# A change to a kernel

A Trainium2 kernel in Tile. Each change is traced through the code before it is run; then its result is given, and at the end why.

## The inputs

From the reference program:

~~~python
D_MODEL = 1024
BATCH = 1
SEQ = 4096
DEPTH = 1
DEC_BATCH = 1
DEC_SEQ = 32
PAST_LEN = 1024
CHUNK = 64
D_CONV = 512
CONV_A_WIDTH = 3
N_HEADS_GDN = 4
HEAD_DIM = 128
D_GDN = N_HEADS_GDN * HEAD_DIM
D_QKV = 3 * D_GDN
CONV_QKV_WIDTH = 4
D_MIX = D_CONV + D_GDN
PROJ_SIZES = (D_CONV, D_CONV, D_CONV, D_CONV, D_QKV, D_GDN, N_HEADS_GDN, N_HEADS_GDN)
D_PROJ = 4 * D_CONV + D_QKV + D_GDN + 2 * N_HEADS_GDN
RMS_EPS = 1e-6
L2_EPS = 1e-6
kernel_name = "hybrid_shortconv_gated_deltanet_stream_step"
_drawn_inputs = setup_inputs
def setup_inputs(seed: int = 0) -> dict:
    key = jax.random.key(seed)
    ks = jax.random.split(key, 16)
    f32 = jnp.float32
    x_prompt = jax.random.normal(ks[0], (BATCH, SEQ, D_MODEL), f32)
    x_sample = jax.random.normal(ks[1], (DEC_BATCH, DEC_SEQ, D_MODEL), f32)
    cache_conv_a = jax.random.normal(ks[2], (DEPTH, DEC_BATCH, CONV_A_WIDTH - 1, D_CONV), f32)
    cache_conv_qkv = jax.random.normal(ks[3], (DEPTH, DEC_BATCH, CONV_QKV_WIDTH - 1, D_QKV), f32)
    state_gdn = 0.1 * jax.random.normal(ks[4], (DEPTH, DEC_BATCH, N_HEADS_GDN, HEAD_DIM, HEAD_DIM), f32)
    ln_pre = 1.0 + 0.01 * jax.random.normal(ks[5], (DEPTH, D_MODEL), f32)
    w_in = jax.random.normal(ks[6], (DEPTH, D_MODEL, D_PROJ), f32) * D_MODEL ** -0.5
    conv_a_w = jax.random.normal(ks[7], (DEPTH, CONV_A_WIDTH, D_CONV), f32) * CONV_A_WIDTH ** -0.5
    conv_qkv_w = jax.random.normal(ks[8], (DEPTH, CONV_QKV_WIDTH, D_QKV), f32) * CONV_QKV_WIDTH ** -0.5
    a_log = jnp.log(jax.random.uniform(ks[9], (DEPTH, N_HEADS_GDN), f32, 1.0, 16.0))
    dt_bias = 0.1 * jax.random.normal(ks[10], (DEPTH, N_HEADS_GDN), f32)
    gdn_norm_w = 1.0 + 0.01 * jax.random.normal(ks[11], (DEPTH, HEAD_DIM), f32)
    w_out = jax.random.normal(ks[12], (DEPTH, D_MIX, D_MODEL), f32) * D_MIX ** -0.5
    ln_post = 1.0 + 0.01 * jax.random.normal(ks[13], (DEPTH, D_MODEL), f32)
    return {"x_prompt": x_prompt, "x_sample": x_sample,
            "cache_conv_a": cache_conv_a, "cache_conv_qkv": cache_conv_qkv, "state_gdn": state_gdn,
            "ln_pre": ln_pre, "w_in": w_in, "conv_a_w": conv_a_w, "conv_qkv_w": conv_qkv_w,
            "a_log": a_log, "dt_bias": dt_bias, "gdn_norm_w": gdn_norm_w,
            "w_out": w_out, "ln_post": ln_post}
def setup_inputs(seed=0):
    import zlib
    import numpy as np
    out = dict(_drawn_inputs(seed))
    spreads = {}
    factors = {'state_gdn': 25.52,
     'ln_pre': 3.383,
     'dt_bias': 4.901,
     'gdn_norm_w': 64.0,
     'ln_post': 42.063,
     'cache_conv_a': 4.179,
     'cache_conv_qkv': 3.889}
    for name, (base, spread) in spreads.items():
        noise = np.random.default_rng([zlib.crc32(name.encode()), seed]).standard_normal(out[name].shape)
        drawn = base * np.exp(spread * noise) if base else spread * noise
        out[name] = __import__('jax').numpy.asarray(drawn.astype(out[name].dtype))
    for name, factor in factors.items():
        out[name] = (out[name] * factor).astype(out[name].dtype)
    return out
~~~

## The kernel

This version passes the check below.

~~~python
import math
from contextlib import ExitStack
import concourse.bass as bass
import concourse.tile as tile
from concourse import mybir
from concourse._compat import with_exitstack
from concourse.masks import make_identity
F16 = mybir.dt.float16
BF16 = mybir.dt.bfloat16
F32 = mybir.dt.float32
I32 = mybir.dt.int32
AF = mybir.ActivationFunctionType
ALU = mybir.AluOpType
PSUM = bass.MemoryType.PSUM
DRAM = bass.MemoryType.DRAM
P = 128
D = 1024
KT = D // P
NH = 4
NB1 = 256
NB2 = 512
EPS = 1e-6
HS = 10
WS = 14
EXP_MASK = 0x7F800000
BIT = 1 << 23
def bc(ap, axis, n):
    shape = list(ap.shape)
    shape.insert(axis, n)
    return ap.unsqueeze(axis).to_broadcast(shape)
@with_exitstack
def hybrid_kernel(
    ctx: ExitStack,
    tc: tile.TileContext,
    x_prompt, x_sample, cache_conv_a, cache_conv_qkv, state_gdn, ln_pre, w_in,
    conv_a_w, conv_qkv_w, a_log, dt_bias, gdn_norm_w, w_out, ln_post,
    y_prompt, y_sample, nca_p, ncq_p, ngd_p, nca_s, ncq_s, ngd_s,
):
    nc = tc.nc
    V, G, A, T = nc.vector, nc.gpsimd, nc.scalar, nc.tensor
    SEQ = x_prompt.shape[1]
    NS = x_sample.shape[1]
    dma = nc.sync.dma_start
    x_p, x_s = x_prompt[0], x_sample[0]
    w_in, w_out = w_in[0], w_out[0]
    cp = ctx.enter_context(tc.tile_pool(name="cp", bufs=1))
    wp = ctx.enter_context(tc.tile_pool(name="wp", bufs=1))
    dp = ctx.enter_context(tc.tile_pool(name="dp", bufs=1, space=DRAM))
    def const(shape, dtype, name):
        return cp.tile(shape, dtype, tag=name, name=name)
    ident = const([P, P], F32, "ident")
    make_identity(nc, ident)
    tri = const([P, P], BF16, "tri")
    G.memset(tri, 1.0)
    G.affine_select(out=tri, in_=tri, pattern=[[1, P]], compare_op=ALU.is_ge, fill=0.0,
                    base=0, channel_multiplier=-1)
    rev = const([P, P], BF16, "rev")
    V.tensor_scalar(rev, tri, -1.0, 1.0, ALU.mult, ALU.add)
    hm = const([P, 1], F32, "hm")
    V.memset(hm[0:64], 1.0)
    V.memset(hm[64:128], 0.0)
    ctr = const([P, P + 1], BF16, "ctr")
    V.tensor_scalar(ctr[:, 0:P], tri, hm, None, ALU.subtract)
    V.tensor_scalar(ctr[:, P:P + 1], hm, -1.0, None, ALU.mult)
    ctr_s = const([NS, NS + 1], BF16, "ctrs")
    V.memset(ctr_s, 0.0)
    V.tensor_copy(ctr_s[:, 0:NS], tri[0:NS, 0:NS])
    ones16 = const([P, P], BF16, "ones16")
    V.memset(ones16, 1.0)
    one1 = const([1, 1], F32, "one1")
    V.memset(one1, 1.0)
    mneg = const([P, P], F32, "mneg")
    G.memset(mneg, 0.0)
    G.affine_select(out=mneg, in_=mneg, pattern=[[1, P]], compare_op=ALU.is_ge, fill=-1e4,
                    base=0, channel_multiplier=-1)
    lnp = const([P, KT], F32, "lnp")
    dma(lnp, ln_pre[0].rearrange("(k p) -> p k", p=P))
    nea = const([P, NH], F32, "nea")
    dma(nea, a_log[0:1, :].to_broadcast([P, NH]))
    A.activation(nea, nea, AF.Exp)
    V.tensor_scalar(nea, nea, -1.0, None, ALU.mult)
    dtb = const([P, NH], F32, "dtb")
    dma(dtb, dt_bias[0:1, :].to_broadcast([P, NH]))
    gwc = const([P, 1], F32, "gwc")
    dma(gwc, gdn_norm_w[0].rearrange("(p o) -> p o", o=1))
    usc = const([P, 32], F32, "usc")
    ug = const([P, 8], F32, "ug")
    cw = const([P, 4, 12], F32, "cw")
    ca = const([P, 3, 4], F32, "ca")
    def rsqrt(x, y, t):
        V.tensor_scalar(t.bitcast(I32), x.bitcast(I32), 1, None, ALU.logical_shift_right)
        V.tensor_scalar(y.bitcast(I32), t.bitcast(I32), -1, float(0x5F3759DF), ALU.mult, ALU.add)
        for _ in range(3):
            V.tensor_tensor(t, y, y, ALU.mult)
            V.scalar_tensor_tensor(t, t, -0.5, x, ALU.mult, ALU.mult)
            V.scalar_tensor_tensor(y, t, 1.5, y, ALU.add, ALU.mult)
    NB2P = SEQ // NB2
    hTd = [dp.tile([P, 2, KT, NB2], F16, tag=f"hTd{i}", name=f"hTd{i}") for i in range(NB2P)]
    hTd_s = dp.tile([P, 2, KT, NS], F16, tag="hTds", name="hTds")
    mgd = [dp.tile([P, NH, NB2], F32, tag=f"mgd{i}", name=f"mgd{i}") for i in range(NB2P)]
    mgd_s = dp.tile([P, NH, NS], F32, tag="mgds", name="mgds")
    wad = [dp.tile([P, 2, KT, P], F16, tag=f"wad{i}", name=f"wad{i}") for i in range(16)]
    blocks1 = [dict(s=1, n=NS, o=0, C=NS, first=True, last=True, id="s")]
    for i in range(SEQ // NB1):
        blocks1.append(dict(s=0, n=NB1, o=i * NB1, C=P, first=i == 0, last=i == SEQ // NB1 - 1, id=str(i)))
    blocks2 = [dict(s=1, n=NS, o=0, first=True, last=True, id="s")]
    for i in range(NB2P):
        blocks2.append(dict(s=0, n=NB2, o=i * NB2, first=i == 0, last=i == NB2P - 1, id=str(i)))
    def w_tile(slot, ct):
        hi = wp.tile([P, KT, P], F16, tag=f"wh{slot}", name=f"wh_{ct}")
        lo = wp.tile([P, KT, P], F16, tag=f"wl{slot}", name=f"wl_{ct}")
        return hi, lo
    W = {}
    wg = wp.tile([P, KT, 16], F16, tag="wg", name="wg")
    pp = ctx.enter_context(tc.tile_pool(name="pp", bufs=2, space=PSUM))
    def bank(tag, shape, nm):
        return pp.tile(shape, F32, tag=tag, bufs=1 if tag in "om" else 2, name=f"{tag}{nm}")
    early = ExitStack()
    late = ExitStack()
    pl = late.enter_context(tc.tile_pool(name="pl", bufs=1, side="right"))
    pe = early.enter_context(tc.tile_pool(name="pe", bufs=1, side="left"))
    def te(shape, dtype, tag, bufs=1, nm=""):
        return pe.tile(shape, dtype, tag=tag, bufs=bufs, name=f"{tag}{nm}")
    def tl(shape, dtype, tag, bufs=1, nm=""):
        return pl.tile(shape, dtype, tag=tag, bufs=bufs, name=f"{tag}{nm}")
    def prep(ct, hi, lo, c0, n, uout=None, urow_out=None):
        w = te([P, D], F32, "xt", 3, f"w{ct}").rearrange("p (k c) -> p k c", k=KT)[:, :, :n]
        dma(w, w_in[:, c0:c0 + n].rearrange("(k p) c -> p k c", p=P))
        V.tensor_tensor(w, w, bc(lnp, 2, n), ALU.mult)
        ab = te([P, D], BF16, "jb", 1, f"w{ct}").rearrange("p (k c) -> p k c", k=KT)[:, :, :n]
        A.activation(ab, w, AF.Abs)
        L = bank("g", [P, P], f"L{ct}")[:, :n]
        for k in range(KT):
            T.matmul(L, ones16, ab[:, k, :], start=k == 0, stop=k == KT - 1)
        e = te([P, P], I32, "we", 1, f"_{ct}")[:, :n]
        V.tensor_scalar(e.bitcast(F32), L, 2.0 ** -100, None, ALU.max)
        V.tensor_scalar(e, e, EXP_MASK, None, ALU.bitwise_and)
        s = te([P, P], I32, "wsc", 1, f"_{ct}")[:, :n]
        V.tensor_scalar(s, e, -1, float((254 + WS) * BIT), ALU.mult, ALU.add)
        V.tensor_tensor(w, w, bc(s.bitcast(F32), 1, KT), ALU.mult)
        A.activation(hi, w, AF.Copy)
        G.tensor_tensor(lo, w, hi, ALU.subtract)
        if urow_out is not None:
            V.tensor_scalar(urow_out.bitcast(I32), e, 1, float(-(WS + HS) * BIT), ALU.mult, ALU.add)
        else:
            u = te([1, P], I32, "wu", 1, f"_{ct}")
            V.tensor_scalar(u, e[0:1, :], 1, float(-(WS + HS) * BIT), ALU.mult, ALU.add)
            up = bank("g", [P, 1], f"u{ct}")
            T.matmul(up, u.bitcast(F32), one1, start=True, stop=True)
            V.tensor_copy(uout, up)
    order = {"exp": None, "silu": None}
    def queued(kind, fn):
        other = order["silu" if kind == "exp" else "exp"]
        if other is not None:
            with tc.issue_after(other):
                i = fn()
        else:
            i = fn()
        order[kind] = getattr(i, "ins", i)
    def xprep(b):
        n = b["n"]
        sfx = "s" if b["s"] else ""
        hi = te([P, KT, NS if b["s"] else NB1], F16, "hhi" + sfx, 1 if b["s"] else 2, b["id"])
        lo = te([P, KT, NS if b["s"] else NB1], F16, "hlo" + sfx, 1 if b["s"] else 2, b["id"])
        src = x_s if b["s"] else x_p
        for t0 in range(0, n, P):
            m = min(P, n - t0)
            nm = f"{b['id']}_{t0}"
            xt = te([P, D], F32, "xt", 3, nm)
            dma(xt[:m], src[b["o"] + t0:b["o"] + t0 + m, :])
            jb = te([P, D], BF16, "jb", 1, nm)
            ss = te([P, 3], F32, "xss", 2, nm)[:m]
            A.activation(jb[:m], xt[:m], AF.Square, accum_out=ss[:, 0:1])
            V.tensor_scalar(ss[:, 0:1], ss[:, 0:1], 2.0 ** (-2 * HS) / D, EPS * 2.0 ** (-2 * HS), ALU.mult, ALU.add)
            rsqrt(ss[:, 0:1], ss[:, 1:2], ss[:, 2:3])
            A.activation(xt[:m], xt[:m], AF.Copy, scale=ss[:, 1:2])
            for q in range(2):
                tp = bank("g", [P, 4, P], f"x{nm}_{q}")
                for k in range(4):
                    T.transpose(tp[:, k, :m], xt[:m, (4 * q + k) * P:(4 * q + k + 1) * P], ident[:m, :m])
                A.activation(hi[:, 4 * q:4 * q + 4, t0:t0 + m], tp[:, :, :m], AF.Copy)
                V.tensor_tensor(lo[:, 4 * q:4 * q + 4, t0:t0 + m], tp[:, :, :m],
                                hi[:, 4 * q:4 * q + 4, t0:t0 + m], ALU.subtract)
        if b["s"]:
            dma(hTd_s[:, 0], hi)
            dma(hTd_s[:, 1], lo)
        else:
            dst, o = hTd[b["o"] // NB2], b["o"] % NB2
            dma(dst[:, 0, :, o:o + n], hi)
            dma(dst[:, 1, :, o:o + n], lo)
        b["hi"], b["lo"] = hi, lo
    def gates(b):
        C = b["C"]
        nch = b["nch"] = b["n"] // C
        nr = nch * NH
        hi, lo = b["hi"], b["lo"]
        nm = b["id"]
        def small(shape, tag, dtype=F32, bufs=2):
            return (tl if tag in ("E3", "bl", "bls") else te)(shape, dtype, tag, bufs, nm)
        gp = bank("g", [P, 2, 16], f"gate{nm}")[:C, :nch]
        for c in range(nch):
            for k in range(KT):
                T.matmul(gp[:, c, :], hi[:, k, c * C:(c + 1) * C], wg[:, k, :], start=k == 0, stop=False)
            for k in range(KT):
                T.matmul(gp[:, c, 0:8], lo[:, k, c * C:(c + 1) * C], wg[:, k, 0:8], start=False, stop=k == KT - 1)
        g16 = small([P, 2, 16], "g16")[:C, :nch]
        V.tensor_copy(g16, gp)
        z = small([P, 2, 8], "gz")[:C, :nch]
        V.tensor_tensor(z, g16[:, :, 0:8], g16[:, :, 8:16], ALU.add)
        V.tensor_tensor(z, z, bc(ug[:C], 1, nch), ALU.mult)
        V.tensor_tensor(z[:, :, 0:4], z[:, :, 0:4], bc(dtb[:C], 1, nch), ALU.add)
        ex = small([P, 2, 8], "gex")[:C, :nch]
        V.scalar_tensor_tensor(ex[:, :, 0:4], z[:, :, 0:4], -1.0, z[:, :, 0:4], ALU.mult, ALU.min)
        V.tensor_scalar(ex[:, :, 4:8], z[:, :, 4:8], -1.0, None, ALU.mult)
        queued("exp", lambda: A.activation(ex, ex, AF.Exp))
        u = small([P, 2, 8], "gu")[:C, :nch]
        V.tensor_scalar(u, ex, 1.0, None, ALU.add)
        sp = small([P, 2, 4], "gsp")[:C, :nch]
        queued("exp", lambda: A.activation(sp, u[:, :, 0:4], AF.Ln))
        ru = small([P, 2, 8], "ru")[:C, :nch]
        V.reciprocal(ru, u)
        beta = small([P, 2, NH], "beta")[:C, :nch]
        V.tensor_copy(beta, ru[:, :, 4:8])
        V.scalar_tensor_tensor(u[:, :, 0:4], u[:, :, 0:4], 1.0, ex[:, :, 0:4], ALU.subtract, ALU.subtract)
        V.tensor_tensor(u[:, :, 0:4], u[:, :, 0:4], ru[:, :, 0:4], ALU.mult)
        V.tensor_tensor(sp, sp, u[:, :, 0:4], ALU.subtract)
        V.scalar_tensor_tensor(sp, z[:, :, 0:4], 0.0, sp, ALU.max, ALU.add)
        V.tensor_tensor(sp, sp, bc(nea[:C], 1, nch), ALU.mult)
        spf = sp.rearrange("p c h -> p (c h)")
        g3 = small([P, 3, 8], "g3", BF16)[:C, :, :nr]
        V.tensor_copy(g3[:, 0], spf)
        V.tensor_tensor(spf, spf, g3[:, 0], ALU.subtract)
        V.tensor_copy(g3[:, 1], spf)
        V.tensor_tensor(g3[:, 2], spf, g3[:, 1], ALU.subtract)
        cm = ctr if C == P else ctr_s
        cs = bank("g", [P, 512], f"cs{nm}")
        pc = cs[:C, 0:9 * nr].rearrange("p (t a e) -> p t a e", t=3, a=3)
        for t, m in enumerate((rev[:C, :C], tri[:C, :C], cm[:C, :C])):
            T.matmul(pc[:, t], m, g3, start=True, stop=True)
        prow = cs[:nr, 128:128 + C + 1]
        for a in range(3):
            T.matmul(prow, g3[:, a, :], cm[:C, :C + 1], start=a == 0, stop=a == 2)
        T.transpose(cs[:nr, 288:288 + C], beta.rearrange("p c h -> p (c h)"), ident[:C, :C])
        E3 = small([P, 4, 8], "E3", bufs=3)[:, :, :nr]
        V.tensor_reduce(E3[:C, 1:4], pc.rearrange("p t a e -> p t e a"), axis=mybir.AxisListType.X, op=ALU.add)
        row = small([8, P + 1], "row", bufs=1)[:nr, :C + 1]
        V.tensor_copy(row, prow)
        brow = small([8, P], "brow", bufs=1)[:nr, :C]
        V.tensor_copy(brow, cs[:nr, 288:288 + C])
        nb = C // 32
        gd = dp.tile([8, P + 1], F32, tag="gd", bufs=2, name=f"gd{nm}")[:nr, :C + 1]
        dma(gd, row)
        bd = dp.tile([8, P], F32, tag="bd", bufs=2, name=f"bd{nm}")[:nr, :C]
        dma(bd, brow)
        sfx = "s" if b["s"] else ""
        bl = small([P, 32], "bl" + sfx, bufs=1)
        if nr * nb < 32:
            V.memset(bl, 0.0)
        for g in range(4):
            dma(bl[32 * g:32 * g + nr * nb], bd.rearrange("r (b i) -> r b i", i=32))
        b["bl"] = bl
        b["gd"], b["E3"] = gd, E3
        E3v = E3.rearrange("p t (c h) -> p t c h", h=NH)
        b["egl"], b["ed"], b["e1"], b["beta"] = E3v[:, 0], E3v[:C, 1], E3v[:C, 2], beta
    def decays(b):
        C, nch, E3 = b["C"], b["nch"], b["E3"]
        nr = nch * NH
        sfx = "s" if b["s"] else ""
        gB = te([P, nr, C + 1], F32, "gB" + sfx, 1, b["id"])
        dma(gB, b["gd"].unsqueeze(0).to_broadcast([P, nr, C + 1]))
        V.tensor_tensor(E3[:, 0], gB[:, :, C - 1], gB[:, :, C], ALU.subtract)
        def exps():
            if C < P:
                A.activation(E3[:, 0], E3[:, 0], AF.Exp)
                return A.activation(E3[:C, 1:3], E3[:C, 1:3], AF.Exp)
            return A.activation(E3[:, 0:3], E3[:, 0:3], AF.Exp)
        queued("exp", exps)
        E = gB[:C, :, :C]
        for c in range(nch):
            for i in range(c * NH, (c + 1) * NH):
                V.scalar_tensor_tensor(E[:, i], E[:, i], E3[:C, 3, i:i + 1], mneg[:C, :C], ALU.subtract, ALU.min)
            queued("exp", lambda: A.activation(E[:, c * NH:(c + 1) * NH], E[:, c * NH:(c + 1) * NH], AF.Exp))
        b["E"] = E
    def proj(b, cts, nm):
        n = b["n"]
        pt = bank("pj", [P, 2, NB1], f"{b['id']}_{nm}")
        for i, ct in enumerate(cts):
            wh, wl = W[ct]
            for k in range(KT):
                T.matmul(pt[:, i, :n], wh[:, k, :], b["hi"][:, k, :n], start=k == 0, stop=False)
                T.matmul(pt[:, i, :n], wh[:, k, :], b["lo"][:, k, :n], start=False, stop=False)
                T.matmul(pt[:, i, :n], wl[:, k, :], b["hi"][:, k, :n], start=False, stop=k == KT - 1)
        return pt
    def qkv_pair(b, c0, dst):
        n = b["n"]
        pt = proj(b, (16 + c0, 17 + c0), f"c{c0}")
        u = te([P, 2, 3 + NB1], F32, "u", 2, f"{b['id']}_{c0}")
        V.tensor_copy(u[:, :, 0:3], b["hist"][:, c0:c0 + 2, :])
        A.activation(u[:, :, 3:3 + n], pt[:, :, :n], AF.Copy)
        V.tensor_copy(b["hist_new"][:, c0:c0 + 2, :], u[:, :, n:n + 3])
        for i in range(2):
            d = dst[:, i]
            V.tensor_scalar(d, u[:, i, 0:n], cw[:, 0, c0 + i:c0 + i + 1], None, ALU.mult)
            for j in range(1, 4):
                V.scalar_tensor_tensor(d, u[:, i, j:j + n], cw[:, j, c0 + i:c0 + i + 1], d, ALU.mult, ALU.add)
        queued("silu", lambda: A.activation(dst, dst, AF.Silu))
    def z_pair(b, c0):
        n = b["n"]
        pt = proj(b, (28 + c0, 29 + c0), f"z{c0}")
        for i in range(2):
            queued("silu", lambda: A.activation(b["zg"][:, c0 + i, :n], pt[:, i, :n], AF.Silu,
                                                scale=usc[:, 28 + c0 + i:29 + c0 + i]))
    def stage1(b, c):
        C = b["C"]
        qk = b["qk"]
        sl = slice(c * C, (c + 1) * C)
        ss = b["ss"]
        nm = f"{b['id']}_{c}"
        jk = te([P, P], BF16, "jk", 2, nm)
        for x in range(2):
            tp = bank("g", [P, NH, P], f"t{x}{nm}")
            for h in range(NH):
                T.transpose(tp[:C, h, :], qk[:, h, x, sl], ident)
            for h in range(NH):
                A.activation(jk[:C], tp[:C, h, :], AF.Square, accum_out=ss[:, c, x, h:h + 1])
            if x == 0:
                kd = tl([P, NH, P], F32, "kd", 4, nm)[:C]
                V.tensor_tensor(kd, tp[:C], bc(b["ed"][:, c], 2, P), ALU.mult)
                b["kd"].append(kd)
        M = tl([P, NH, P], F32, "M", 4, nm)[:C, :, :C]
        at = tl([P, NH, P], F32, "at", 4, nm)[:C]
        E = b["E"][:, c * NH:(c + 1) * NH]
        for g in range(2):
            gq = bank("g", [P, 2, 2, P], f"q{g}{nm}")[:C, :, :, :C]
            for h in range(2):
                T.matmul(gq[:, h], qk[:, 2 * g + h, 0, sl], qk[:, 2 * g + h, :, sl], start=True, stop=True)
            V.tensor_tensor(M[:, 2 * g:2 * g + 2], gq[:, :, 0], E[:, 2 * g:2 * g + 2], ALU.mult)
            V.tensor_tensor(at[:, 2 * g:2 * g + 2, :C], gq[:, :, 1], E[:, 2 * g:2 * g + 2], ALU.mult)
        b["M"].append(M)
        b["at"].append(at)
        for q in range(C // 32):
            s = slice(32 * q, 32 * q + 32)
            dma(b["lad"][c, :, q].rearrange("h j i -> j h i"), M[s, :, s])
    def rnorms(b):
        C, nch = b["C"], b["nch"]
        r = te([P, 2, 2, NH], F32, "r", 2, b["id"])[:C, :nch]
        rf = r.rearrange("p c x h -> p (c x h)")
        rt = te([P, 2, 2, NH], F32, "rt", 2, b["id"])[:C, :nch].rearrange("p c x h -> p (c x h)")
        sf = b["ss"].rearrange("p c x h -> p (c x h)")
        V.tensor_scalar(sf, sf, EPS, None, ALU.add)
        rsqrt(sf, rf, rt)
        sm = tl([P, 5, 2, NH], F32, "sm", 3, b["id"])[:C, :, :nch]
        rk, rq = r[:, :, 0], r[:, :, 1]
        br, nb_, nbe, cc, c2 = (sm[:, i] for i in range(5))
        V.tensor_tensor(br, b["beta"], rk, ALU.mult)
        V.scalar_tensor_tensor(nb_, br, -1.0, rk, ALU.mult, ALU.mult)
        V.tensor_tensor(nbe, nb_, b["e1"], ALU.mult)
        V.tensor_scalar(cc, rq, P ** -0.5, None, ALU.mult)
        V.scalar_tensor_tensor(c2, cc, 1.0 / P, cc, ALU.mult, ALU.mult)
        b.update(br=br, nb_=nb_, nbe=nbe, cc=cc, c2=c2)
    def subst(b):
        nb = b["C"] // 32
        nl = b["nch"] * NH * nb
        la = tl([P, 32, 32], F32, "la", 1, b["id"])
        lt = tl([P, 32, 8], F32, "lt", 1, b["id"])
        if nl < 32:
            G.memset(la, 0.0)
        for g in range(4):
            dma(la[32 * g:32 * g + nl], b["lad"].rearrange("c h q j i -> (c h q) j i"))
        rl = tl([P, 32], F32, "rl", 1, b["id"])
        V.tensor_scalar(rl, la.rearrange("p a b -> p (a b)")[:, ::33], EPS, None, ALU.add)
        V.reciprocal(rl, rl)
        V.tensor_tensor(rl, rl, b["bl"], ALU.mult)
        G.memset(lt, 0.0)
        for g in range(4):
            G.memset(lt.rearrange("p a b -> p (a b)")[32 * g:32 * g + 32, 64 * g:64 * g + 64:9], 1.0)
        G.tensor_tensor(la, la, bc(rl, 1, 32), ALU.mult)
        for j in range(31):
            r, w = 31 - j, min(j + 1, 8)
            tm = tl([P, 192], F32, "ltm", 1, f"{b['id']}_{j}")[:, :r * w].rearrange("p (r w) -> p r w", w=w)
            G.tensor_tensor(tm, bc(la[:, j, j + 1:32], 2, w), bc(lt[:, j, 0:w], 1, r), ALU.mult)
            G.tensor_tensor(lt[:, j + 1:32, 0:w], lt[:, j + 1:32, 0:w], tm, ALU.subtract)
        ltd = dp.tile([4, 32, 256], F32, tag="ltd", bufs=2, name=f"ltd{b['id']}")
        dma(ltd.rearrange("g l f -> (g l) f"), lt.rearrange("p a b -> p (a b)"))
        b["Tc"] = []
        for c in range(b["nch"]):
            tcl = te([P, NH, 32], F32, "Tcs", 1, "s") if b["s"] else tl([P, NH, 32], F32, "Tc", 2, f"{b['id']}_{c}")
            tcl = tcl[:b["C"]]
            src = ltd[:, c * NH * nb:(c + 1) * NH * nb].rearrange("g (h q) f -> g h (q f)", q=nb)
            src = src.rearrange("g h (p e) -> p h g e", e=8)
            for h in range(NH):
                dma(tcl[:, h].rearrange("p (g e) -> p g e", e=8), src[:, h])
            b["Tc"].append(tcl)
    NU = 2
    Us = [tl([P, NH, P], F32, f"U{i}") for i in range(NU)]
    for u in Us:
        G.memset(u, 0.0)
    ucount = [0]
    def merge(b, c):
        C = b["C"]
        nb = C // 32
        Tc, M, nb_ = b["Tc"][c], b["M"][c], b["nb_"]
        U = Us[ucount[0] % NU]
        ucount[0] += 1
        b["U"].append(U)
        for q in range(nb):
            s = slice(32 * q, 32 * q + 32)
            V.transpose(U[s, :, s], Tc[s])
        if nb == 1:
            return
        nm = f"{b['id']}_{c}"
        X = tl([P, NH, 32], F32, "X", 1, nm)
        pm = bank("m", [P, 512], nm)
        px = pm[:, 0:128].rearrange("p (h e) -> p h e", h=NH)
        pu = pm[:, 128:256].rearrange("p (h e) -> p h e", h=NH)
        pt = pm[0:64, 256:512].rearrange("p (h e) -> p h e", h=NH)
        py = pm[:, 0:256].rearrange("p (h e) -> p h e", h=NH)
        pv = pt
        for q in (0, 2):
            s0, s1 = slice(32 * q, 32 * q + 32), slice(32 * q + 32, 32 * q + 64)
            for h in range(NH):
                T.matmul(px[s1, h], M[s0, h, s1], Tc[s0, h], start=True, stop=True)
            V.tensor_tensor(X[s1], px[s1], bc(nb_[s1, c], 2, 32), ALU.mult)
        for q in (0, 2):
            s0, s1 = slice(32 * q, 32 * q + 32), slice(32 * q + 32, 32 * q + 64)
            for h in range(NH):
                T.matmul(pu[s0, h], X[s1, h], U[s1, h, s1], start=True, stop=True)
            A.activation(U[s0, :, s1], pu[s0], AF.Copy)
        for h in range(NH):
            T.transpose(pt[:, h], U[0:64, h, 0:64], ident[:64, :64])
        Y = tl([P, NH, 64], F32, "Y", 1, nm)
        T1 = Y[0:64]
        A.activation(T1, pt, AF.Copy)
        for h in range(NH):
            T.matmul(py[64:128, h], M[0:64, h, 64:128], T1[:, h], start=True, stop=True)
        V.tensor_tensor(Y[64:128], py[64:128], bc(nb_[64:128, c], 2, 64), ALU.mult)
        for h in range(NH):
            T.matmul(pv[:, h], Y[64:128, h], U[64:128, h, 64:128], start=True, stop=True)
        A.activation(U[0:64, :, 64:128], pv, AF.Copy)
    state = {}
    def rec_a(b, c):
        C = b["C"]
        nm = f"{b['id']}_{c}"
        sl = slice(c * C, (c + 1) * C)
        qk, v, U, kd = b["qk"], b["v"], b["U"][c], b["kd"][c]
        S = state[b["s"]]
        vt = bank("r", [P, NH, P], f"t{nm}")[:C]
        for h in range(NH):
            T.transpose(vt[:, h], v[:, h, sl], ident)
        R = tl([P, NH, P], F32, "R", 2, nm)[:C]
        for h in range(NH):
            A.activation(R[:, h], vt[:, h], AF.Copy, scale=b["br"][:, c, h:h + 1])
        pk = bank("r", [P, NH, P], f"k{nm}")[:C]
        for h in range(NH):
            T.matmul(pk[:, h], qk[:, h, 0, sl], S[:, h], start=True, stop=True)
        for h in range(NH):
            V.scalar_tensor_tensor(R[:, h], pk[:, h], b["nbe"][:, c, h:h + 1], R[:, h], ALU.mult, ALU.add)
        pq = bank("r", [P, NH, P], f"q{nm}")[:C]
        for h in range(NH):
            T.matmul(pq[:, h], qk[:, h, 1, sl], S[:, h], start=True, stop=True)
        o = tl([P, NH, P], F32, "o", 2, nm)[:C]
        for h in range(NH):
            A.activation(o[:, h], pq[:, h], AF.Copy, scale=b["e1"][:, c, h:h + 1])
        pv = bank("r", [P, NH, P], f"v{nm}")[:C]
        for h in range(NH):
            T.matmul(pv[:, h], U[:C, h, :C], R[:, h], start=True, stop=True)
        vn = tl([P, NH, P], F32, "vn", 1, nm)[:C]
        A.activation(vn, pv, AF.Copy)
        pS = bank("r", [P, NH, P], f"S{nm}")
        for h in range(NH):
            T.matmul(pS[:, h], kd[:, h], vn[:, h], start=True, stop=True)
        Sn = tl([P, NH, P], F32, "S", 3, nm)
        for h in range(NH):
            V.scalar_tensor_tensor(Sn[:, h], S[:, h], b["egl"][:, c, h:h + 1], pS[:, h], ALU.mult, ALU.add)
        state[b["s"]] = Sn
        b["rec"] = (o, vn)
    def rec_b(b, c):
        C = b["C"]
        nm = f"{b['id']}_{c}"
        sl = slice(c * C, (c + 1) * C)
        o, vn = b["rec"]
        po = bank("o", [P, NH, P], f"o{nm}")[:C]
        for h in range(NH):
            T.matmul(po[:, h], b["at"][c][:, h, :C], vn[:, h], start=True, stop=True)
        V.tensor_tensor(o, o, po, ALU.add)
        so = tl([P, 3, NH], F32, "so", 2, nm)[:C]
        jk = b["at"][c]
        for h in range(NH):
            A.activation(jk[:, h], o[:, h], AF.Square, accum_out=so[:, 0, h:h + 1])
        f = so[:, 1]
        V.tensor_tensor(so[:, 0], so[:, 0], b["c2"][:, c], ALU.mult)
        V.tensor_scalar(so[:, 0], so[:, 0], EPS, None, ALU.add)
        rsqrt(so[:, 0], f, so[:, 2])
        V.tensor_tensor(f, f, b["cc"][:, c], ALU.mult)
        V.tensor_tensor(o, o, bc(f, 2, P), ALU.mult)
        pm = bank("o", [P, NH, P], f"m{nm}")[:, :, :C]
        for h in range(NH):
            T.transpose(pm[:, h], o[:, h], ident[:C, :C])
        mg = b["zg"][:, :, sl]
        V.scalar_tensor_tensor(mg, pm, gwc, mg, ALU.mult, ALU.mult)
        if b["s"]:
            dma(mgd_s, mg)
        else:
            o0 = b["o"] + c * C
            dma(mgd[o0 // NB2][:, :, o0 % NB2:o0 % NB2 + C], mg)
    def setup_block(b):
        b["nch"] = b["n"] // b["C"]
        b["qk"] = tl([P, NH, 2, NB1], F32, "qk", 3, b["id"])
        b["v"] = tl([P, NH, NB1], F32, "v", 2, b["id"])
        b["zg"] = tl([P, NH, NB1], F32, "zg", 2, b["id"])
        b["hist_new"] = te([P, 12, 3], F32, "hist", 4, b["id"])
        b["ss"] = te([P, 2, 2, NH], F32, "ss", 2, b["id"])[:b["C"], :b["nch"]]
        nb = b["C"] // 32
        b["lad"] = dp.tile([2, NH, 4, 32, 32], F32, tag=f"lad{nb}", bufs=2, name=f"lad{b['id']}")[:b["nch"], :, :nb]
        b["kd"], b["M"], b["at"], b["U"] = [], [], [], []
    def prep_b(ct):
        W[ct] = w_tile(ct - 16, ct)
        prep(ct, W[ct][0], W[ct][1], ct * P, P, uout=usc[:, ct:ct + 1])
        if ct < 28:
            c = ct - 16
            V.tensor_tensor(cw[:, :, c], cw[:, :, c], usc[:, ct:ct + 1].to_broadcast([P, 4]), ALU.mult)
    wa_next = [0]
    def prep_a():
        ct = wa_next[0]
        if ct >= 16:
            return
        wa_next[0] += 1
        hl = te([P, D], F32, "xt", 3, f"wa{ct}").bitcast(F16).rearrange("p (x k c) -> p x k c", x=2, k=KT)
        prep(ct, hl[:, 0], hl[:, 1], ct * P, P, uout=usc[:, ct:ct + 1])
        dma(wad[ct], hl)
    def init_hist(b, ct):
        c = ct - 16
        inv = te([P, 1], I32, "inv", 2, f"{ct}")
        V.tensor_scalar(inv, usc[:, ct:ct + 1].bitcast(I32), -1, float(254 * BIT), ALU.mult, ALU.add)
        V.tensor_scalar(b["hist"][:, c], hq[:, :, c], inv.bitcast(F32), None, ALU.mult)
    def out_hist(b):
        ho = te([P, 3, 12], F32, "ho", 1, b["id"])
        V.tensor_tensor(ho.rearrange("p j c -> p c j"), b["hist_new"], bc(usc[:, 16:28], 2, 3), ALU.mult)
        hp = bank("g", [36, P], f"ho{b['id']}")
        T.transpose(hp, ho.rearrange("p j c -> p (j c)"), ident)
        hr = te([36, P], F32, "cst", 1, "hr" + b["id"])
        V.tensor_copy(hr, hp)
        dma((ncq_s if b["s"] else ncq_p)[0, 0].rearrange("j (c p) -> (j c) p", p=P), hr)
    def out_state(b):
        dma((ngd_s if b["s"] else ngd_p)[0, 0].rearrange("h k v -> k h v"), state[b["s"]])
    groups = [blocks1[0:2]] + [[b] for b in blocks1[2:]]
    smp = blocks1[0]
    xprep(smp)
    prep("g", wg[:, :, 0:8], wg[:, :, 8:16], 4096, 8, urow_out=ug)
    xprep(blocks1[1])
    cst = te([48, P], F32, "cst")
    dma(cst, conv_qkv_w[0].rearrange("j (c p) -> (j c) p", p=P))
    cps = bank("g", [P, 48], "cst")
    T.transpose(cps, cst, ident[:48, :48])
    V.tensor_copy(cw.rearrange("p j c -> p (j c)"), cps)
    cst2 = te([36, P], F32, "cst")
    dma(cst2, cache_conv_qkv[0, 0].rearrange("j (c p) -> (j c) p", p=P))
    cps2 = bank("g", [P, 36], "cst2")
    T.transpose(cps2, cst2, ident[:36, :36])
    hq = te([P, 3, 12], F32, "hq")
    V.tensor_copy(hq.rearrange("p j c -> p (j c)"), cps2)
    S0 = tl([P, NH, P], F32, "S", 3, "s0")
    dma(S0, state_gdn[0, 0].rearrange("h k v -> k h v"))
    state[1] = S0
    Z0 = tl([P, NH, P], F32, "S", 3, "z0")
    V.memset(Z0, 0.0)
    state[0] = Z0
    for b in groups[0]:
        gates(b)
        decays(b)
        b["hist"] = te([P, 12, 3], F32, "hist", 4, f"i{b['id']}")
    V.memset(blocks1[1]["hist"], 0.0)
    steps = [("k", 4), ("k", 6), ("q", 0), ("q", 2), ("v", 8), ("v", 10), ("z", 0), ("z", 2)]
    def finish(prevs, si):
        for p in prevs:
            n = p["nch"]
            if si == 0:
                merge(p, 0)
            elif si == 1:
                if n > 1:
                    merge(p, 1)
                rec_a(p, 0)
            elif si == 2:
                rec_b(p, 0)
                if n > 1:
                    rec_a(p, 1)
            elif si == 3:
                if n > 1:
                    rec_b(p, 1)
                if p["last"]:
                    out_state(p)
    prevs = []
    for gi, grp in enumerate(groups):
        for b in grp:
            setup_block(b)
            if gi:
                b["hist"] = groups[gi - 1][-1]["hist_new"]
        for si, (kind, c0) in enumerate(steps):
            if gi == 0:
                for c in (c0, c0 + 1):
                    ct = (28 if kind == "z" else 16) + c
                    prep_b(ct)
                    if kind != "z":
                        init_hist(smp, ct)
            for b in grp:
                n = b["n"]
                if kind == "z":
                    z_pair(b, c0)
                elif kind == "v":
                    qkv_pair(b, c0, b["v"][:, c0 - 8:c0 - 6, :n])
                else:
                    h0 = c0 % 4
                    qkv_pair(b, c0, b["qk"][:, h0:h0 + 2, 0 if kind == "k" else 1, :n])
            finish(prevs, si)
            if si == 2 and gi + 1 < len(groups):
                xprep(groups[gi + 1][0])
            if si in (4, 5):
                for b in grp:
                    if si - 4 < b["nch"]:
                        stage1(b, si - 4)
            if si == 5:
                for b in grp:
                    rnorms(b)
                    subst(b)
            if si == 3 and gi + 1 < len(groups):
                gates(groups[gi + 1][0])
            if si == 6 and gi >= 1 or si == 2 and gi == 4:
                prep_a()
        if gi + 1 < len(groups):
            decays(groups[gi + 1][0])
        for b in grp:
            if b["last"]:
                out_hist(b)
        prevs = grp
    while wa_next[0] < 16:
        prep_a()
    early.close()
    for si in range(4):
        finish(prevs, si)
    late.close()
    pe2 = ctx.enter_context(tc.tile_pool(name="pe2", bufs=1, side="left", reuse_waits="tile"))
    pl2 = ctx.enter_context(tc.tile_pool(name="pl2", bufs=1, side="right", reuse_waits="tile"))
    def t2(shape, dtype, tag, bufs=1, nm=""):
        return pe2.tile(shape, dtype, tag=tag, bufs=bufs, name=f"{tag}{nm}")
    def t3(shape, dtype, tag, bufs=1, nm=""):
        return pl2.tile(shape, dtype, tag=tag, bufs=bufs, name=f"{tag}{nm}")
    for a in range(4):
        for g in (2, 1, 0, 3):
            ct = 4 * g + a
            W[ct] = w_tile(ct, ct)
            dma(W[ct][0], wad[ct][:, 0])
            dma(W[ct][1], wad[ct][:, 1])
    csa = t2([12, P], F32, "csta")
    dma(csa, conv_a_w[0].rearrange("j (c p) -> (j c) p", p=P))
    cpa = bank("g", [P, 12], "cpa")
    T.transpose(cpa, csa, ident[:12, :12])
    uu = t2([P, 4], F32, "uu")
    V.tensor_tensor(uu, usc[:, 4:8], usc[:, 8:12], ALU.mult)
    inv = t2([P, 4], I32, "inva")
    V.tensor_scalar(inv, uu.bitcast(I32), -1, float(254 * BIT), ALU.mult, ALU.add)
    V.tensor_tensor(ca, cpa.rearrange("p (j c) -> p j c", c=4), bc(uu, 1, 3), ALU.mult)
    csa2 = t2([8, P], F32, "csta", 1, "2")
    dma(csa2, cache_conv_a[0, 0].rearrange("j (c p) -> (j c) p", p=P))
    cpa2 = bank("g", [P, 8], "cpa2")
    T.transpose(cpa2, csa2, ident[:8, :8])
    hsa = t2([P, 4, 2], F32, "hista", 4, "s")
    V.tensor_tensor(hsa.rearrange("p c j -> p j c"), cpa2.rearrange("p (j c) -> p j c", c=4),
                    bc(inv.bitcast(F32), 1, 2), ALU.mult)
    hza = t2([P, 4, 2], F32, "hista", 4, "z")
    V.memset(hza, 0.0)
    lnq = t3([P, D], F32, "lnq")
    woh = t3([P, KT, D], F16, "woh")
    wol = t3([P, KT, D], F16, "wol")
    rm = t3([P, KT], F32, "rm")
    def prep_out(m):
        w = t3([P, D], F32, "xr", 2, f"w{m}")
        dma(w, w_out[m * P:(m + 1) * P, :])
        jk = t3([P, D], F32, "y", 1, f"w{m}")
        L = t3([P, 1], F32, "woL", 2, f"{m}")
        A.activation(jk, w, AF.Abs, accum_out=L)
        e = t3([P, 2], I32, "woe", 2, f"{m}")
        V.tensor_scalar(L, L, 2.0 ** -100, None, ALU.max)
        V.tensor_scalar(e[:, 0:1], L.bitcast(I32), EXP_MASK, None, ALU.bitwise_and)
        V.tensor_scalar(e[:, 1:2], e[:, 0:1], -1, float((254 + WS) * BIT), ALU.mult, ALU.add)
        V.tensor_scalar(rm[:, m:m + 1].bitcast(I32), e[:, 0:1], 1, float(-WS * BIT), ALU.mult, ALU.add)
        V.tensor_scalar(w, w, e[:, 1:2].bitcast(F32), None, ALU.mult)
        A.activation(woh[:, m], w, AF.Copy)
        V.tensor_tensor(wol[:, m], w, woh[:, m], ALU.subtract)
    def a_start(b, i):
        n = b["n"]
        if b["s"]:
            hTs = t2([P, 2, KT, NB2], F16, "hT", 2, "s").rearrange("p x k n -> p (x k n)")
            b["hT"] = hTs[:, 0:2 * KT * NS].rearrange("p (x k n) -> p x k n", x=2, k=KT)
            dma(b["hT"], hTd_s)
            b["hist"] = hsa
        else:
            b["hT"] = t2([P, 2, KT, NB2], F16, "hT", 2, b["id"])
            dma(b["hT"], hTd[b["o"] // NB2])
            b["hist"] = hza if b["first"] else blocks2[i - 1]["hist_new"]
        b["hist_new"] = t2([P, 4, 2], F32, "hista", 4, b["id"])
        sfx = "s" if b["s"] else ""
        b["ma"] = []
        b["mg"] = None
    def a_tile(b, a):
        n = b["n"]
        hT = b["hT"]
        pts = []
        for g, tag in ((2, "pj"), (1, "pj"), (0, "g"), (3, "g")):
            pt = bank(tag, [P, NB2], f"a{b['id']}_{a}_{g}")[:, :n]
            wh, wl = W[4 * g + a]
            for k in range(KT):
                T.matmul(pt, wh[:, k], hT[:, 0, k, :n], start=k == 0, stop=False)
                T.matmul(pt, wh[:, k], hT[:, 1, k, :n], start=False, stop=False)
                T.matmul(pt, wl[:, k], hT[:, 0, k, :n], start=False, stop=k == KT - 1)
            pts.append(pt)
        pX, pC, pB, pZ = pts
        nm = f"{b['id']}_{a}"
        xs = t2([P, NB2], F32, "xs", 1, nm)[:, :n]
        A.activation(xs, pX, AF.Copy)
        cx = t2([P, 2 + NB2], F32, "cx", 1, nm)
        V.tensor_copy(cx[:, 0:2], b["hist"][:, a])
        V.tensor_tensor(cx[:, 2:2 + n], pC, xs, ALU.mult)
        V.tensor_copy(b["hist_new"][:, a], cx[:, n:n + 2])
        cv = xs
        V.tensor_scalar(cv, cx[:, 0:n], ca[:, 0, a:a + 1], None, ALU.mult)
        for j in (1, 2):
            V.scalar_tensor_tensor(cv, cx[:, j:j + n], ca[:, j, a:a + 1], cv, ALU.mult, ALU.add)
        V.scalar_tensor_tensor(cv, pB, usc[:, a:a + 1], cv, ALU.mult, ALU.mult)
        if b["s"]:
            y = t2([P, NS], F32, "mas", 4, nm)
        else:
            y = t2([P, NB2], F32, "ma", 5, nm)
        A.activation(y, pZ, AF.Silu, scale=usc[:, 12 + a:13 + a])
        V.tensor_tensor(y, cv, y, ALU.mult)
        b["ma"].append(y)
    def mix_pair(b):
        n = b["n"]
        if b["s"]:
            mg = t3([P, NH, NS], F32, "mgs", 1, "s")
            dma(mg, mgd_s)
        else:
            mg = t3([P, NH, NB2], F32, "mg", 1, b["id"])
            dma(mg, mgd[b["o"] // NB2])
        mix = b["ma"] + [mg[:, h] for h in range(NH)]
        ap_ = bank("r", [P, NB2], f"am{b['id']}")[:, :n]
        for i, m in enumerate((4, 5, 6, 7, 0, 1, 2, 3)):
            ab = t3([P, NB2], BF16, "mab", 2, f"{b['id']}_{m}")[:, :n]
            A.activation(ab, mix[m], AF.Abs, scale=rm[:, m:m + 1])
            T.matmul(ap_, ones16, ab, start=i == 0, stop=i == KT - 1)
        e = t3([P, NB2], I32, "me", 1, b["id"])[:, :n]
        V.tensor_scalar(e.bitcast(F32), ap_, 2.0 ** -100, None, ALU.max)
        V.tensor_scalar(e, e, EXP_MASK, None, ALU.bitwise_and)
        s = t3([P, NB2], I32, "msc", 1, b["id"])[:, :n]
        V.tensor_scalar(s, e, -1, float((254 + WS) * BIT), ALU.mult, ALU.add)
        V.tensor_scalar(e[0:1], e[0:1], 1, float(-WS * BIT), ALU.mult, ALU.add)
        nt = (n + P - 1) // P
        ip = bank("r", [P, 4], f"ip{b['id']}")
        for t in range(nt):
            m = min(P, n - t * P)
            T.matmul(ip[:m, t:t + 1], e[0:1].bitcast(F32)[:, t * P:t * P + m], one1, start=True, stop=True)
        iv = t3([P, 4], F32, "iv", 2, b["id"])
        V.tensor_copy(iv[:min(P, n), :nt], ip[:min(P, n), :nt])
        if b["s"]:
            mh, ml = (t3([P, KT, NS], F16, x, 1, "s") for x in ("mhs", "mls"))
        else:
            mh, ml = (t3([P, KT, NB2], F16, x, 1, b["id"]) for x in ("mh", "ml"))
        for m in range(KT):
            V.scalar_tensor_tensor(mix[m], mix[m], rm[:, m:m + 1], s.bitcast(F32), ALU.mult, ALU.mult)
            A.activation(mh[:, m], mix[m], AF.Copy)
            V.tensor_tensor(ml[:, m], mix[m], mh[:, m], ALU.subtract)
        b["pair"] = (mh, ml, iv)
    def out_tile(b, t):
        mh, ml, iv = b["pair"]
        src, dst = (x_s, y_sample[0]) if b["s"] else (x_p, y_prompt[0])
        m = min(P, b["n"] - t * P)
        r0 = b["o"] + t * P
        ts = slice(t * P, t * P + m)
        nm = f"{b['id']}_{t}"
        xt = t3([P, D], F32, "xr", 2, nm)[:m]
        dma(xt, src[r0:r0 + m, :])
        ss = t3([P, 4], F32, "oss", 2, nm)[:m]
        y = t3([P, D], F32, "y", 1, nm)[:m]
        ops = []
        for hf, tag in enumerate(("r", "om"[t % 2])):
            op = bank(tag, [P, 512], f"w{nm}")[:m]
            cs = slice(hf * 512, hf * 512 + 512)
            for k in range(KT):
                T.matmul(op, mh[:, k, ts], woh[:, k, cs], start=k == 0, stop=False)
                T.matmul(op, mh[:, k, ts], wol[:, k, cs], start=False, stop=False)
                T.matmul(op, ml[:, k, ts], woh[:, k, cs], start=False, stop=k == KT - 1)
            A.activation(y[:, cs], op, AF.Square, scale=iv[:m, t:t + 1], accum_out=ss[:, hf:hf + 1])
            ops.append(op)
        V.tensor_tensor(ss[:, 0:1], ss[:, 0:1], ss[:, 1:2], ALU.add)
        V.tensor_scalar(ss[:, 0:1], ss[:, 0:1], 1.0 / D, EPS, ALU.mult, ALU.add)
        rsqrt(ss[:, 0:1], ss[:, 1:2], ss[:, 2:3])
        V.tensor_tensor(ss[:, 1:2], ss[:, 1:2], iv[:m, t:t + 1], ALU.mult)
        for hf, op in enumerate(ops):
            cs = slice(hf * 512, hf * 512 + 512)
            V.scalar_tensor_tensor(y[:, cs], op, ss[:, 1:2], lnq[:m, cs], ALU.mult, ALU.mult)
        G.tensor_tensor(xt, y, xt, ALU.add)
        dma(dst[r0:r0 + m, :], xt)
    def out_conv_a(b):
        ho = t2([P, 2, 4], F32, "hoa", 1, b["id"])
        V.tensor_tensor(ho.rearrange("p j c -> p c j"), b["hist_new"], bc(uu, 2, 2), ALU.mult)
        hp = bank("g", [8, P], f"hoa{b['id']}")
        T.transpose(hp, ho.rearrange("p j c -> p (j c)"), ident)
        hr = t2([8, P], F32, "csta", 1, "hr" + b["id"])
        V.tensor_copy(hr, hp)
        dma((nca_s if b["s"] else nca_p)[0, 0].rearrange("j (c p) -> (j c) p", p=P), hr)
    def out_block(b):
        for t in range((b["n"] + P - 1) // P):
            out_tile(b, t)
    sb, pb = blocks2[0], blocks2[1:]
    a_start(sb, 0)
    for a in range(4):
        a_tile(sb, a)
    out_conv_a(sb)
    dma(lnq, ln_post[0:1, :].to_broadcast([P, D]))
    a_start(pb[0], 1)
    for a in range(4):
        a_tile(pb[0], a)
    for m in range(KT):
        prep_out(m)
    mix_pair(sb)
    out_block(sb)
    for i, b in enumerate(pb):
        mix_pair(b)
        if i + 1 < len(pb):
            a_start(pb[i + 1], i + 2)
            a_tile(pb[i + 1], 0)
        out_block(b)
        if i + 1 < len(pb):
            for a in range(1, 4):
                a_tile(pb[i + 1], a)
        else:
            out_conv_a(b)
_INS = ["x_prompt", "x_sample", "cache_conv_a", "cache_conv_qkv", "state_gdn", "ln_pre", "w_in",
        "conv_a_w", "conv_qkv_w", "a_log", "dt_bias", "gdn_norm_w", "w_out", "ln_post"]
def _outs(seq, dec):
    return [
        ((1, seq, D), "float32"), ((1, dec, D), "float32"),
        ((1, 1, 2, 512), "float32"), ((1, 1, 3, 1536), "float32"), ((1, 1, NH, P, P), "float32"),
        ((1, 1, 2, 512), "float32"), ((1, 1, 3, 1536), "float32"), ((1, 1, NH, P, P), "float32"),
    ]
def kernel(**inputs):
    import numpy as _np
    import concourse.bacc as _bacc
    from concourse.bass_utils import run_bass_kernel_spmd as _run
    nc = _bacc.Bacc("TRN2", target_bir_lowering=False, num_devices=1)
    arrays, args = {}, []
    for name in _INS:
        a = _np.ascontiguousarray(inputs[name])
        arrays[f"in_{name}_dram"] = a
        args.append(nc.dram_tensor(f"in_{name}_dram", a.shape, mybir.dt.from_np(a.dtype), kind="ExternalInput").ap())
    outs = _outs(inputs["x_prompt"].shape[1], inputs["x_sample"].shape[1])
    for i, (shape, dtype) in enumerate(outs):
        args.append(nc.dram_tensor(f"out_{i}_dram", shape, mybir.dt.from_np(_np.dtype(dtype)), kind="ExternalOutput").ap())
    with tile.TileContext(nc, schedule_with_timeline_sim=True) as tc:
        hybrid_kernel(tc, *args)
    r = _run(nc, [arrays], core_ids=[0])
    return tuple(r.results[0][f"out_{i}_dram"] for i in range(len(outs)))
~~~

## The check

Each version is built for the chip and then run in the instruction-level simulator with its race detector on. The run must end, and the outputs must be finite and agree with the reference within bounds. A version can fail by a data race, a semaphore race, a deadlock, NaN or inf, wrong values, a read of memory that it has not written, or a refusal by the build. The simulator fills memory that was never written with NaN and refuses most reads of bytes that still belong to an earlier tile. Tile gives a tile its slot at its first write; tiles of one tag take their slots in the order in which the code first writes them, while other ready work may be reordered; a deadlock over slots is found when the kernel is built.

## Change 1, to the kernel above

~~~diff
--- before.py
+++ after.py
@@ -126,10 +126,11 @@
     def prep(ct, hi, lo, c0, n, uout=None, urow_out=None):
         w = te([P, D], F32, "xt", 3, f"w{ct}").rearrange("p (k c) -> p k c", k=KT)[:, :, :n]
         dma(w, w_in[:, c0:c0 + n].rearrange("(k p) c -> p k c", p=P))
-        V.tensor_tensor(w, w, bc(lnp, 2, n), ALU.mult)
+        first = ct == "g" or ct >= 16
+        (G if first else V).tensor_tensor(w, w, bc(lnp, 2, n), ALU.mult)
         ab = te([P, D], BF16, "jb", 1, f"w{ct}").rearrange("p (k c) -> p k c", k=KT)[:, :, :n]
         A.activation(ab, w, AF.Abs)
-        L = bank("g", [P, P], f"L{ct}")[:, :n]
+        L = bank("r" if first else "m", [P, P], f"L{ct}")[:, :n]
         for k in range(KT):
             T.matmul(L, ones16, ab[:, k, :], start=k == 0, stop=k == KT - 1)
         e = te([P, P], I32, "we", 1, f"_{ct}")[:, :n]
@@ -139,13 +140,13 @@
         V.tensor_scalar(s, e, -1, float((254 + WS) * BIT), ALU.mult, ALU.add)
         V.tensor_tensor(w, w, bc(s.bitcast(F32), 1, KT), ALU.mult)
         A.activation(hi, w, AF.Copy)
-        G.tensor_tensor(lo, w, hi, ALU.subtract)
+        (V if first and ct != "g" and ct % 2 else G).tensor_tensor(lo, w, hi, ALU.subtract)
         if urow_out is not None:
             V.tensor_scalar(urow_out.bitcast(I32), e, 1, float(-(WS + HS) * BIT), ALU.mult, ALU.add)
         else:
             u = te([1, P], I32, "wu", 1, f"_{ct}")
             V.tensor_scalar(u, e[0:1, :], 1, float(-(WS + HS) * BIT), ALU.mult, ALU.add)
-            up = bank("g", [P, 1], f"u{ct}")
+            up = bank("o" if first else "m", [P, 1], f"u{ct}")
             T.matmul(up, u.bitcast(F32), one1, start=True, stop=True)
             V.tensor_copy(uout, up)
     order = {"exp": None, "silu": None}
@@ -546,8 +547,9 @@
     groups = [blocks1[0:2]] + [[b] for b in blocks1[2:]]
     smp = blocks1[0]
     xprep(smp)
-    prep("g", wg[:, :, 0:8], wg[:, :, 8:16], 4096, 8, urow_out=ug)
+    prep_b(20)
     xprep(blocks1[1])
+    prep_b(21)
     cst = te([48, P], F32, "cst")
     dma(cst, conv_qkv_w[0].rearrange("j (c p) -> (j c) p", p=P))
     cps = bank("g", [P, 48], "cst")
@@ -565,9 +567,8 @@
     Z0 = tl([P, NH, P], F32, "S", 3, "z0")
     V.memset(Z0, 0.0)
     state[0] = Z0
+    prep("g", wg[:, :, 0:8], wg[:, :, 8:16], 4096, 8, urow_out=ug)
     for b in groups[0]:
-        gates(b)
-        decays(b)
         b["hist"] = te([P, 12, 3], F32, "hist", 4, f"i{b['id']}")
     V.memset(blocks1[1]["hist"], 0.0)
     steps = [("k", 4), ("k", 6), ("q", 0), ("q", 2), ("v", 8), ("v", 10), ("z", 0), ("z", 2)]
@@ -596,10 +597,15 @@
             if gi:
                 b["hist"] = groups[gi - 1][-1]["hist_new"]
         for si, (kind, c0) in enumerate(steps):
+            if gi == 0 and si == 4:
+                for b in grp:
+                    gates(b)
+                    decays(b)
             if gi == 0:
                 for c in (c0, c0 + 1):
                     ct = (28 if kind == "z" else 16) + c
-                    prep_b(ct)
+                    if ct not in W:
+                        prep_b(ct)
                     if kind != "z":
                         init_hist(smp, ct)
             for b in grp:
@@ -622,7 +628,7 @@
                 for b in grp:
                     rnorms(b)
                     subst(b)
-            if si == 3 and gi + 1 < len(groups):
+            if si == (3 if gi else 6) and gi + 1 < len(groups):
                 gates(groups[gi + 1][0])
             if si == 6 and gi >= 1 or si == 2 and gi == 4:
                 prep_a()
~~~

### Trace

1. The diff, hunk by hunk.
- Hunk 1, `prep`: adds `first = ct == "g" or ct >= 16`. The `lnp` multiply moves to GpSimd when `first`. `L` moves from PSUM tag "g" to "r" (first) or "m".
- Hunk 2, `prep`: the `lo` subtract moves to VectorE for odd ct >= 16. `up` moves from "g" to "o" (first) or "m".
- Hunk 3: `prep("g", ...)` is removed between the two `xprep` calls. `prep_b(20)` and `prep_b(21)` are inserted there, touching `W`, `usc`, `cw`.
- Hunk 4: `prep("g", ...)` comes after `Z0`. `gates` and `decays` of group 0 are removed here.
- Hunk 5: `gates` and `decays` of group 0 run at si == 4. `prep_b` is skipped when `ct in W`.
- Hunk 6: for gi == 0, `gates` of group 1 moves from si == 3 to si == 6.

2. Hunk 1, legality. For ct == "g" the `or` short-circuits, so no string is compared with 16. `G.tensor_tensor(w, w, bc(lnp, 2, n), ...)` has `w` in pool `pe` and `lnp` in pool `cp`, both SBUF fp32; the Trainium skill, page "PSUM — Partial Sum Buffer", bars GpSimd only from PSUM. `lnp` is filled by its DMA at the top. Its GpSimd neighbours are the `lo` subtracts; each touches the same partitions it reads, and Tile adds the waits.

3. Hunks 1 and 2, PSUM slots. Tags pj, g, r have 2 slots and o, m have 1 (`tag in "om"`): 8 banks, before and after. `L` [128,128] and `up` [128,1] fit in a bank, so tag sizes stay at one bank. With "m" and one slot, in `prep_a`, can `up` wait on `L` in a cycle? `L` is last read by `V.tensor_scalar(e.bitcast(F32), L, ...)`. `up` is written by a matmul from `u`, which comes from `e`. `L` is therefore released before `up` needs the slot. `pm` in `merge` shares "m" and is finished by `A.activation(U[0:64, :, 64:128], pv, AF.Copy)`, which needs nothing from a later `prep_a`. Tags "r" and "o" with `first` are used only in group 0, where `prevs` is empty and no `rec_a` or `rec_b` has been traced. Both matmul groups open with `start`, so old bits in the new banks do not matter.

4. Hunk 2, the VectorE subtract. For ct = 21, 23, 17, and so on, `V.tensor_tensor(lo, w, hi, ...)` takes fp32 and fp16 SBUF inputs that both start at partition 0 and writes fp16 SBUF. The operands are legal, and `hi` is written by the line above.

5. Hunk 3, what `prep_b(20)` reads. The body is:
`prep(ct, W[ct][0], W[ct][1], ct * P, P, uout=usc[:, ct:ct + 1])`, then for ct < 28
`V.tensor_tensor(cw[:, :, c], cw[:, :, c], usc[:, ct:ct + 1].to_broadcast([P, 4]), ALU.mult)`.
For ct = 20, c = 4; for ct = 21, c = 5. `usc[:, 20]` is written by `V.tensor_copy(uout, up)` just before. The other input is `cw[:, :, 4]`.

6. Who writes `cw` before that read? It is created by `cw = const([P, 4, 12], F32, "cw")` with no memset and no DMA. Its only filling write is `V.tensor_copy(cw.rearrange("p j c -> p (j c)"), cps)`, after `dma(cst, conv_qkv_w...)` and the transpose. The new trace order is: `xprep(smp)`, `prep_b(20)`, `xprep(blocks1[1])`, `prep_b(21)`, `cst` load, transpose, copy into `cw`. Both scalings now come before the copy. Tile draws dependencies from trace order, so the copy is a write after those reads and writes, and must follow them. The multiply for c = 4 is the first instruction to touch `cw`. It reads 128 partitions × 4 elements (offsets 4, 16, 28, 40 of each 48-element row) that the kernel has not written. The multiply for c = 5 does the same at offsets 5, 17, 29, 41. This holds on every schedule.

7. What follows that read. The products of unwritten bytes land in `cw[:, :, 4:6]`, and the copy from `cps` then overwrites all 48 columns. Any NaN therefore stays inside `cw` and does not reach an output. In the loop at gi = 0, si = 0, `ct` is 20 and 21, both already in `W`, so `if ct not in W` skips `prep_b` and columns 4 and 5 are never scaled by `usc`. The size of the missing factor: L sums 1024 values of about 3.383 × 0.8 / 32 ≈ 0.085, about 87, so `e` is 2^6 and `usc` is 2^(6−24) = 2^−18. In `qkv_pair(b, 4, ...)` the k channels of heads 0 and 1 enter Silu about 2^18 too large, which makes Silu act as Relu. The l2 norm removes the scale but not the changed shape, so the outputs would be wrong if the run went on. Magnitudes near 1e6, squared and summed, stay finite in fp32. This fault comes after the read in step 6.

8. `init_hist(smp, 20)` still runs at si = 0. It reads `usc[:, 20]` (written in step 5) and `hq` (written before the loop); both exist.

9. Hunks 4 and 5, late gates. `wg` and `ug` are written by `prep("g")` before the loop, ahead of si = 4. The first users of the gate results are `stage1` (`b["ed"]`, `b["E"]`) later in si = 4, then `rnorms` (`beta`, `e1`) and `subst` (`bl`) at si = 5, all after the block at the top of si = 4. `gates` reads `hi` and `lo` of block 0. Tag "hhi" has 2 slots: block 0 and block 1 (`xprep` at si = 2); block 2 arrives at gi = 1, si = 2, after block 0's last `proj`. No slot is short there.

10. Hunk 6. Tag "beta" has 2 slots: "s", "0", then "1". In the new order `gates` of block 1 is at si = 6, after `rnorms` at si = 5 has read both earlier tiles. Tag "bl" has 1 slot: block 0's is read by `subst` at si = 5, before block 1's is written at si = 6. "E3" has 3 slots (s, 0, 1), and block 2's comes at gi = 1, si = 3, after `rec_a` of "s" at si = 1. `decays` of group 1 at the end of gi = 0 finds `b["gd"]` from si = 6. The `queued` edges point only to earlier-traced instructions, so they form no cycle.

11. Weighing. Steps 2 to 4 and 8 to 10 close: the engine moves are legal and the slot orders have no cycle. The first fault is the in-place multiply in `prep_b(20)`, which reads `cw[:, :, 4]` before the copy from `cps` writes it; this is certain on every schedule and happens near the start. Second is the unscaled convolution weights of k heads 0 and 1, giving wrong values at the end, which would be the result if the early read passed unreported. A NaN report on the way is a lesser possibility. The forecast is a read of memory never written.

Verdict before the run: it reads memory that it has not written, or goes out of bounds (chance of passing: 2 in 100).

### Result

The version read memory that it had not written, or went out of bounds.

~~~text
RuntimeError: Attempt to read data for sbuf tensor cw_103 (id: 21) accessed memory that's uninitialized
~~~

## Trying a fix

Step 6 found this fault: `cw_103` in the message is its `cw`, read unwritten by the scaling in `prep_b(20)`. A repair has to fill `cw` before both early scalings; hoisting the `cst` lines above `prep_b(20)` also cures step 7's missing factor.

~~~diff
--- before.py
+++ after.py
@@ -548,7 +548,4 @@
     smp = blocks1[0]
     xprep(smp)
-    prep_b(20)
-    xprep(blocks1[1])
-    prep_b(21)
     cst = te([48, P], F32, "cst")
     dma(cst, conv_qkv_w[0].rearrange("j (c p) -> (j c) p", p=P))
@@ -556,4 +553,7 @@
     T.transpose(cps, cst, ident[:48, :48])
     V.tensor_copy(cw.rearrange("p j c -> p (j c)"), cps)
+    prep_b(20)
+    xprep(blocks1[1])
+    prep_b(21)
     cst2 = te([36, P], F32, "cst")
     dma(cst2, cache_conv_qkv[0, 0].rearrange("j (c p) -> (j c) p", p=P))
~~~

The copy from `cps` now writes all 48 columns before columns 4 and 5 are scaled, and nothing overwrites the scaled values. The moved lines need only `ident` and one slot each of `cst` and "g", so no tile or bank is added. The remaining risk is a slot cycle or value fault hidden behind the first failure, in the late `gates` or in tag "m"; the counts of steps 3, 9 and 10 speak against it. Chance of passing: 91 in 100.

The patched version passed the check.

The run confirms that with the copy from `cps` above both `prep_b` calls the check passes; the patched version was not run on a chip. The patch cures the fault: both scalings read loaded weights, and their products survive. It gives up the two early calls' place ahead of the `cst` load. The `cw` multiply alone could instead have been moved below the copy, outside `if ct not in W`.

## Why change 1 failed

The rule comes from the code and the result: what a VectorE instruction reads of a tile must be written, in trace order, before it, and an in-place multiply is a read. In the original kernel every `prep_b` call stood in the step loop, below the copy that fills the weights, and that order protected the multiply. A chip would be harmed too, as the code settles (not run): the lost scaling of step 7 makes k of heads 0 and 1 wrong there.

The trace in hindsight. Step 6 decided the case: it asked who writes `cw` before the moved `prep_b(20)` and found only the later copy. The result settles the doubt of step 11: the read is reported as uninitialized memory, ahead of any NaN or wrong value. The unscaled columns of step 7 were not run to an output. Step 1 puts `prep_b(21)` between the two `xprep` calls; the diff puts it after the second, as step 6 has it. Step 2 leaves out GpSimd neighbours of the moved multiply: the memsets of `Us` come before `prep_b(20)`, and `subst` of group 0 comes before `prep_b(28)`. Neither slip bears on the cause. The patched version keeps the engine moves, the new PSUM tags and the late `gates`, and its pass agrees in the simulator with steps 2 to 4 and 8 to 10, though no run tested those hunks one by one.

To carry over. When a call to a helper is hoisted earlier, list every tile the helper reads, above all those it updates in place, and check that the write which fills each one still stands above the new call. Check also that no later full write erases the update while a guard skips the repeat.
